# A change to a kernel

A Trainium2 kernel in raw Bass. Each change is traced through the code before it is run; then its result is given, and at the end why.

## The inputs

From the reference program:

~~~python
D_MODEL = 1024
BATCH = 1
SEQ = 512
DEPTH = 2
GRID_W = 64
CTX_LEN = 256
Q_BLOCK = 128
WINDOW = 128
ROPE_BASE = 10000.0
EPS = 1e-6
NEG_INF = -1e30
MLA_HEADS = 8
MLA_NOPE = 64
MLA_ROPE = 32
MLA_V = 64
MLA_Q_RANK = 256
MLA_KV_RANK = 256
GQA_HEADS = 8
GQA_KV_HEADS = 2
GQA_DIM = 64
WIN_HEADS = 8
WIN_KV_HEADS = 2
WIN_DIM = 64
CONV_CH = 512
CONV_K = 3
AB_MIX = MLA_HEADS * MLA_V + GQA_HEADS * GQA_DIM
AB_SPLIT = (MLA_Q_RANK, MLA_KV_RANK, MLA_ROPE,
            GQA_HEADS * GQA_DIM, GQA_KV_HEADS * GQA_DIM, GQA_KV_HEADS * GQA_DIM,
            AB_MIX)
AB_IN = sum(AB_SPLIT)
CD_MIX = WIN_HEADS * WIN_DIM + CONV_CH
CD_SPLIT = (WIN_HEADS * WIN_DIM, WIN_KV_HEADS * WIN_DIM, WIN_KV_HEADS * WIN_DIM,
            CONV_CH, CONV_CH, CONV_CH, CD_MIX)
CD_IN = sum(CD_SPLIT)
PLE_DIM = 256
HEAD_DIM = 128
MIX_WIDTH = D_MODEL
N_HEADS_A = MIX_WIDTH // (2 * HEAD_DIM)
A_QK_DIM = HEAD_DIM // 2
A_V_DIM = HEAD_DIM
N_HEADS_B = MIX_WIDTH // (2 * HEAD_DIM)
QBLK = 128
def setup_inputs(seed=0):
    out = dict(first_inputs(seed))
    for name, value in second_inputs(seed + 1).items():
        if name != "x":
            out[name + "_2"] = value
    return out
def setup_inputs(seed=0):
    import zlib
    import numpy as np
    out = dict(_drawn_inputs(seed))
    spreads = {}
    factors = {'mla_cq_gain': 8.0,
     'mla_ckv_gain': 3.149,
     'mla_q_gain': 8.0,
     'mla_k_gain': 8.0,
     'gqa_q_gain': 8.0,
     'gqa_k_gain': 8.0,
     'win_q_gain': 8.0,
     'win_k_gain': 8.0,
     'win_sink': 8.0,
     'norm_g_2': 5.91,
     'b_forget_2': 8.0,
     'qn_a_2': 8.0,
     'kn_a_2': 8.0,
     'qn_b_2': 8.0,
     'kn_b_2': 8.0,
     'lam_q1_2': 8.0,
     'lam_k1_2': 8.0,
     'lam_q2_2': 2.894,
     'subln_g_2': 8.0,
     'qn_c_2': 8.0,
     'kn_c_2': 8.0}
    for name, (base, spread) in spreads.items():
        noise = np.random.default_rng([zlib.crc32(name.encode()), seed]).standard_normal(out[name].shape)
        drawn = base * np.exp(spread * noise) if base else spread * noise
        out[name] = jnp.asarray(drawn.astype(out[name].dtype))
    for name, factor in factors.items():
        out[name] = (out[name] * factor).astype(out[name].dtype)
    return out
~~~

## The kernel

This version passes the check below. Parts that the changes do not touch are left out, as marked.

~~~python
import math
from contextlib import ExitStack
import numpy as np
import concourse.bass as bass
from concourse import mybir
F32 = mybir.dt.float32
F32R = mybir.dt.float32r
I32 = mybir.dt.int32
ACT = mybir.ActivationFunctionType
ALU = mybir.AluOpType
AX = mybir.AxisListType
P = 128
D = 1024
KT = D // P
NX, NC = 4, 2
NT = NX + NC
XT = list(range(NX))
CT = list(range(NX, NT))
ALL = XT + CT
CW = 512
RAW, SPL = 3, 2
# ... lines 22 to 54 left out
    sel = np.zeros((P, 2))
# ... lines 56 to 60 left out
        self.chunks, self.units, self.splits = [], [], 0
    def chunk(self, name, w, tiles, lhs, evac, split=True, form="row", kts=KT, slabs=2):
# ... lines 63 to 71 left out
def build(nc, io, out, known):
# ... lines 73 to 79 left out
    def to(name, key, by=1):
        s = sem(name)
        counts[name] += by
        assert (name, key) not in noted, (name, key)
        noted[name, key] = counts[name]
        return s, by
    def at(name, key):
        if known is None:
            return sem(name), 1
        return sem(name), known[name, key]
    with ctx:
        def sb(name, shape, dt=F32):
            return ctx.enter_context(nc.sbuf_tensor(name, shape, dt))
        def same_place(*tensors):
            sizes, made = [], []
            for group in tensors:
                inner = ExitStack()
                made.append([inner.enter_context(nc.sbuf_tensor(n, s, d)) for n, s, d in group])
                inner.close()
                sizes.append(sum(4 * math.prod(s[1:]) for _, s, _ in group))
            ctx.enter_context(nc.sbuf_tensor(tensors[0][0][0] + "_place", [P, max(sizes) // 4], F32))
            return [t for group in made for t in group]
        ident = sb("ident", [P, P])
# ... lines 103 to 107 left out
        mod_b = sb("mod_b", [P, 2, 24])
        modc = sb("modc", [P, 2, 24, 2])
# ... lines 110 to 116 left out
        sel = sb("sel", [P, 2])
        silu_pad = sb("silu_pad", [P, KT, 32])
# ... lines 119 to 128 left out
        row_ssq = sb("row_ssq", [P, 2, 8])
        row_rstd = sb("row_rstd", [P, 8])
# ... lines 131 to 138 left out
        ang, turns, mod_row = same_place([("ang", [P, NX, 24], F32), ("turns", [P, NX, 24], F32)], [("mod_row", [P, P], F32)])
        rx = sb("rx", [P, NT, D])
        rz = sb("rz", [P, NT, D])
        gate = sb("gate", [P, 2, D])
# ... lines 143 to 151 stand in the diff
            [("kTg", [P, 2, NT * P], F32R), ("qTl", [P, 2, NT * P], F32R), ("kTl", [P, 2, NT * P], F32R)],
            [("beside_hi", [P, KT, NT * P], F32), ("k_beside", [P, KT, NT * P], F32)],
            [("kTw", [P, KT, NT * P], F32R)])
# ... lines 155 to 170 stand in the diff
        colb, colc = buf6, buf3
        colh = cq[:, :, :].rearrange("p t n -> p (t n)")[:, 0:NX * CW].rearrange("p (c n) -> p c n", c=NX)
        colz = rz[:, 0:NX, CW:D]
        psum = ctx.enter_context(nc.psum_tensor("psum", [P, 8, 512], F32))
        psum_flat = psum[:, :, :].rearrange("p b n -> p (b n)")
        tri, ones = gate[:, 1, 0:P], gate[:, 1, P:2 * P]
        def raw_of(u):
            s_, w_ = u["id"] % RAW, u["chunk"]["width"]
# ... lines 179 to 202 left out
        ST = {}
        def stage(name, items):
            ST[name] = [plan.chunk(f"{name}{i}" if len(items) < 10 else f"{name}_{i}", *it[0], **it[1]) for i, it in enumerate(items)]
        def mod_stage(name, parts):
            stage(name, [((io["mod_w"][i][:, m * P:(m + 1) * P], [0], "silu_c", ("dve", "mod")),
# ... lines 208 to 215 stand in the diff
        wuq, wukv = io["mla_w_uq"][0], io["mla_w_ukv"][0]
        stage("up", [proj(wuq[:, 0:384], ALL, "cT0", ("act", "mq0"), kts=2), proj(wuq[:, 384:768], ALL, "cT0", ("act", "mq1"), kts=2),
                     proj(wukv[:, 0:512], ALL, "cT2", ("act", "mkv0"), kts=2), proj(wukv[:, 512:1024], ALL, "cT2", ("act", "mkv1"), kts=2)])
        mod_stage("modb", [(0, m) for m in range(16, 24)] + [(1, m) for m in range(24)])
        stage("out1", [proj(wout1[:, a:a + 512], tiles, "hT", ("dve", f"res{a // 512}")) for tiles in (XT, CT) for a in (0, 512)])
# ... lines 221 to 248 left out
                    first_bank += len(c["tiles"])
# ... lines 250 to 252 left out
        for u in plan.units:
# ... lines 254 to 256 left out
            s_ = min(range(slots), key=lambda i: -1 if latest[i] is None else latest[i]["split"])
# ... lines 258 to 280 left out
        def modulation_of(i, k, t):
            s_ = int(t in CT)
# ... lines 283 to 298 left out
        turns_at = {
# ... lines 300 to 304 left out
            ("out3", 1, 2): [("g3", 0, 2)], ("out3", 1, 3): [("g3", 2, 4)],
            ("sig3", 0, 1): [("g3", 4, 6)], ("sig3", 0, 2): [("g3", 6, 8)],
            ("in4", 0, -1): [("h4", 0, 4)], ("in4", 0, 1): [("h4", 4, 6)], ("in4", 0, 2): [("h4", 6, 8)],
            ("out4", 0, 3): [("p4", 0, 2)],
# ... lines 309 to 315 stand in the diff
            turns_at["out1", 0, u] = [("m1", 2 * u + 2, 2 * u + 4, XT)]
            turns_at["out1", 1, u] = [("m1", 2 * u + 2, 2 * u + 4, CT)]
        del turns_at["in2", 0, 2]
# ... lines 319 to 329 left out
        def groups_of(name, k0, k1, tiles=None):
            return [(k, g) for k in range(k0, k1) for g in turn[name]["groups"] if tiles is None or g == tiles]
# ... lines 332 to 334 left out
        for name in turn:
            for k in range(turn[name]["slabs"]):
                n_ = len(turn[name]["groups"])
                early = any(where[2] == -1 and item[0] == name and item[1] <= k < item[2]
                            for where, items in turns_at.items() for item in items)
                for i, g in enumerate(turn[name]["groups"]):
# ... lines 341 to 347 stand in the diff
        def units_of(name):
            if name in ("gqa", "mla"):
                return [(h, t) for h in range(8) for t in (0, 4, 1, 5, 2, 3)]
# ... lines 351 to 432 left out
        def preps_of(name):
            out_, d = [], (P if name in STACKED else DK[name])
            qT, kT, _, _ = temps(name)
# ... lines 436 to 469 left out
        def parts_of(name, p_):
            key, _, _, tiles, dst, d = p_
# ... lines 472 to 482 left out
            return ("heads_copied_v" if p_[0] in [q_[0] for q_ in prep_times(name)[-1]] else "heads_copied", (name, p_[0]))
        BEFORE = {"gqa": {("up", 2): (0, 2), ("up", 3): (2, 4)}, "win": {("in2", 5): (0, 2), ("in2", 6): (2, 3)},
                  "diff": {("in3", 7): (0, 1), ("in3", 8): (1, 2)}, "odd": {("in4", 6): (0, 1), ("in4", 7): (1, 2)}}
# ... lines 486 to 491 stand in the diff
            return [(name, p_) for name, where in BEFORE.items() if place in where
                    for p_ in prep_times(name)[-1][slice(*where[place])]]
        def next_heads(name, j):
# ... lines 495 to 527 left out
        def rope_parts(kind, view, t):
            if kind == "grid64":
                v = view.rearrange("p h (b s x) -> p h b s x", b=2, s=2)
                c_, s_ = grid64[:, 0, t], grid64[:, 1, t]
            elif kind == "grid32":
                v = view[:, :, 64:96].rearrange("p h (b s x) -> p h b s x", b=2, s=2)
                c_, s_ = grid32[:, 0, t], grid32[:, 1, t]
            else:
# ... lines 536 to 539 left out
                s_ = sin2[:, t, a:a + half_].unsqueeze(1)
# ... lines 541 to 544 left out
        def evac_of(cname, t):
            return ("evac_" + CHUNK_OF[cname]["evac"][0], (cname, t))
        def last_unit(name, h):
            return max(j for j, (a, _) in enumerate(units_of(name)) if a == h)
# ... lines 549 to 555 stand in the diff
                kind, h = ("mla", 2 * k + 1) if k < 4 else ("gqa", 2 * (k - 4) + 1)
                return [("mixed", (kind, last_unit(kind, h)))]
            if name == "m2":
                return [("mixed", ("win", last_unit("win", 2 * k + 1)))]
# ... lines 560 to 574 left out
        def ahead_of(name):
            return [u for c in ST[name] for u in c["units"]][:SPL]
# ... lines 577 to 591 left out
        def _(eng):
            def load(dst, src, name, key):
                few = name in ("load_small", "load_c")
                eng.dma_start(dst, src, allow_slow_non_contiguous=few).then_inc(*to(name, key, 16))
            def weights(u):
                c, s = u["chunk"], u["id"] % RAW
                if u["id"] >= RAW:
                    before = plan.units[u["id"] - RAW]
                    if before["split"] is None:
                        eng.wait_ge(*at("unit_used", before["id"]))
                    else:
                        eng.wait_ge(*at("split_lo", before["id"]))
                src = c["w"][u["k0"] * P:(u["k0"] + u["slabs"]) * P, :].rearrange("(k p) n -> p k n", p=P)
                load(raw_of(u), src, f"load_w{s}", u["id"])
# ... lines 606 to 610 left out
            load(cvec[0:8, :], io["c"][0].rearrange("(k p) -> k p", p=P), "load_c", 0)
            load(cvec[8:16, :], io["c_ctx"].rearrange("(k p) -> k p", p=P), "load_c", 1)
            load(ident[:, :], io["k_ident"], "load_c", 2)
# ... lines 614 to 625 stand in the diff
                      (bias_causal[:, :], io["k_bias_causal"]), (bias_window[:, :], io["k_bias_window"]),
                      (freq[:, :], io["k_freq"][0].partition_broadcast(P)),
                      (pos_i[:, :], io["positions_2"][0].rearrange("(t p) -> p t", p=P)),
                      (gain_c[:, 0, :], io["norm_g_2"][0].rearrange("(k p) -> p k", p=P)),
                      (gain_c[:, 1, :], io["norm_g_2"][1].rearrange("(k p) -> p k", p=P)),
# ... lines 631 to 638 stand in the diff
            for c in ST["in1"][1:]:
                for u in c["units"]:
                    weights(u)
# ... lines 642 to 650 left out
            for t in CT:
                eng.wait_ge(*at(*summed("out1", t, 1)))
# ... lines 653 to 680 left out
        def _(eng):
            reader = {}
            def bank_free(b):
                if b in reader:
                    eng.wait_ge(*at(*reader[b]))
            def turn_group(name, k, g):
                b = bank_of[name, k, g[0]]
                for w_ in dict.fromkeys(w_ for t in g for w_ in turn_ready(name, t, k)):
                    eng.wait_ge(*at(*w_))
                bank_free(b)
                for n_, t in enumerate(g):
                    mm = eng.transpose(psum[:, b, n_ * P:(n_ + 1) * P], turn[name]["rows"](t, k), ident[:, :])
                mm.then_inc(*to("turned", (name, k, g[0])))
                reader[b] = ("turn_lo", (name, k, g[0]))
            def product(c, operand_ready, groups_beside):
                hi, lo, slab0 = lhs_of[c["lhs"]]
                w = c["width"]
                for i, u in enumerate(c["units"]):
# ... lines 699 to 701 left out
                    groups, n_tiles = groups_beside(i), len(c["tiles"])
                    for n_, t in enumerate(c["tiles"]):
# ... lines 704 to 707 left out
                        for k in range(2):
# ... lines 709 to 720 left out
                            mm = eng.matmul(dst, a[1], ww[0], start=False, stop=last_)
                        if end:
                            reader[b] = evac_of(c["name"], t)
# ... lines 724 to 729 stand in the diff
                known_slabs = set()
                def operand_ready(slab, tiles):
                    if name == "out2" and slab == 4 and slab not in known_slabs:
                        known_slabs.add(slab)
                        eng.wait_ge(*at("conv", ("lo", 3)))
                    for k in (slab, slab + 1):
                        for g in turn[operand[name]]["groups"]:
                            if (k, g[0]) in known_slabs or (name == "out2" and k >= 4) or not set(g) & set(tiles):
                                continue
                            known_slabs.add((k, g[0]))
                            eng.wait_ge(*at("turn_lo", (operand[name], k, g[0])))
                def groups_at(ci, i):
                    return [(item[0], k, g) for item in turns_at.get((name, ci, i), []) for k, g in groups_of(*item)]
                for ci, c in enumerate(ST[name]):
                    for group in groups_at(ci, -1) if name != "in1" else ():
                        turn_group(*group)
# ... lines 746 to 766 stand in the diff
                bank_free(b)
                w_ = raw_of(u)
                for k in range(KT):
                    q = 32 * (k % 4)
                    mm = eng.matmul(psum[q:q + 32, b, 0:P], silu_pad[:, k, :], w_[:, k, :], start=k < 4, stop=k >= 4)
                mm.then_inc(*to("unit_used", u["id"]))
                reader[b] = ("mod_rows", c["name"])
            def turn_modulation(c):
# ... lines 775 to 777 left out
                eng.matmul(psum[:, b, 0:2], mod_row[:, :], sel[:, :], start=True, stop=True).then_inc(*to("mod_turned", c["name"]))
                reader[b] = evac_of(c["name"], 0)
            def spread_gate(i, s, j):
                eng.wait_ge(*at("evac_dve", (last_of_mod[i]["name"], 0)))
                bank_free(7)
                for k in range(4):
                    col = modc[:, i, 16 + 4 * j + k, s:s + 1].broadcast_to([P, P])
                    mm = eng.matmul(psum[:, 7, k * P:(k + 1) * P], col, ident[:, :], start=True, stop=True)
                mm.then_inc(*to("spread", (i, s, j)))
                reader[7] = ("spread_copied", (i, s, j))
            def keep_clock(n_):
                bank_free(6)
                for _ in range(n_):
                    mm = eng.transpose(psum[:, 6, 0:P], ident[:, :], ident[:, :])
                kept[0] += 1
                mm.then_inc(*to("clock_kept", kept[0]))
            kept = [0]
            def running_sums():
# ... lines 796 to 800 left out
                mm = eng.matmul(psum[:, 7, 16:32], ones, gates, start=True, stop=True)
# ... lines 802 to 811 left out
            def prep(name, p_):
                key, _, rows, tiles, _, d = p_
# ... lines 814 to 821 left out
                for n_, t in enumerate(tiles):
                    mm = eng.transpose(psum[0:m_, b, n_ * P:(n_ + 1) * P], rows(t), ident[:, :])
                mm.then_inc(*to("heads_turned", (name, key)))
                reader[b] = copied(name, p_)
            def attention(name):
# ... lines 827 to 835 left out
                for j in range(n_units + lag + 1):
                    if j < n_units:
# ... lines 838 to 862 left out
                        for a, b, c0 in spans:
# ... lines 864 to 867 left out
                            elif name in PARTED:
                                eng.matmul(dst, q_, ks(a, b), start=True, stop=False)
                                eng.matmul(dst, q_, kTl[0:dk, h % 2, a:b], start=False, stop=False)
                                mm = eng.matmul(dst, qTl[0:dk, h % 2, t * P:(t + 1) * P], ks(a, b), start=False, stop=True)
                            else:
                                mm = eng.matmul(dst, q_, ks(a, b), start=True, stop=name != "fox")
                            if name == "fox":
                                mm = eng.matmul(dst, fq[:, h % 2, t * P:(t + 1) * P], fk[:, h % 2, a:b], start=False, stop=True)
# ... lines 876 to 885 left out
                    if lag <= j < n_units + lag:
# ... lines 887 to 890 left out
                        for b0, b1, bk in ((0, nb0, 4), (nb0, nb, 5)):
# ... lines 892 to 894 left out
                            for b in range(b0, b1):
                                mm = eng.transpose(psum[:, bk, (b - b0) * P:(b - b0 + 1) * P], pr[:, i % 2, b * P:(b + 1) * P], ident[:, :])
                            mm.then_inc(*to("probs_turned", (name, i, int(b0 > 0))))
                            reader[bk] = ("probs_a" if b0 == 0 else "probs_b", (name, i))
                    if lag < j:
# ... lines 900 to 906 left out
                        for n_, b in enumerate(bl):
                            mm = eng.matmul(psum[:, 6, 0:dv], prT[:, i % 2, n_ * P:(n_ + 1) * P], v_rows(name, h, b),
                                            start=n_ == 0, stop=n_ == len(bl) - 1)
                        mm.then_inc(*to("product_v", (name, i)))
# ... lines 911 to 920 left out
            eng.wait_ge(*at("load_c", 3))
            eng.transpose(psum[:, 6, 0:48], mod_b_rows, ident[0:48, 0:48]).then_inc(*to("mod_b_turned", 0))
            eng.wait_ge(*at("silu_c", 0))
# ... lines 924 to 930 stand in the diff
            attention("mla")
            products("out1")
            products("in2")
# ... lines 934 to 947 left out
        def _(eng):
            def split_hi(u):
                w = u["chunk"]["width"]
                eng.wait_ge(*at(f"load_w{u['id'] % RAW}", u["id"]))
                before = slot_before(u)
                if before is not None:
                    eng.wait_ge(*at("product", before))
                eng.activation(hi_of(u)[:, :, 0:w], wraw[:, u["id"] % RAW, :, 0:w], ACT.Copy).then_inc(*to("split_hi", u["id"]))
# ... lines 956 to 979 left out
            def evacuate(c, t, n_):
                b, w, kind = c["banks"][n_], c["width"], c["evac"][1]
                eng.wait_ge(*at("product", (c["name"], t)))
                src, scale = psum[:, b, 0:w], 1.0
                if c["name"][:3] in ("in3", "in4"):
                    scale = row_rstd[:, t:t + 1]
# ... lines 986 to 995 left out
                for n2, (a, b2, dst, fn) in enumerate(parts):
                    key = (c["name"], t) if n2 == len(parts) - 1 else (c["name"], t, n2)
                    eng.activation(dst, src[:, a:b2], fn, scale=scale).then_inc(*to("evac_act", key))
            def ahead(name):
                for u in ahead_of(name):
                    split_hi(u)
            def turn_hi(name, k0, k1, tiles=None):
                tr = turn[name]
                hi, _, s0 = tr["dst"]
                for k, g in groups_of(name, k0, k1, tiles):
                    b = bank_of[name, k, g[0]]
                    if "affine" in tr:
                        eng.wait_ge(*at("turn_affine", (name, k, g[0])))
                    else:
                        eng.wait_ge(*at("turned", (name, k, g[0])))
                    scale = gain_c[:, tr["gain"], k:k + 1] if "gain" in tr else 1.0
                    eng.activation(hi[:, s0 + k, g[0] * P:(g[-1] + 1) * P], psum[:, b, 0:len(g) * P], ACT.Copy, scale=scale)\
                       .then_inc(*to("turn_hi", (name, k, g[0])))
            def products(*names, beside=None, then=None):
                done = ahead_of(names[0])
                flat = [(name, i, n_, u) for name in names for i, c in enumerate(ST[name]) for n_, u in enumerate(c["units"])]
                def evacuations(c):
                    if c["evac"][0] == "act":
# ... lines 1019 to 1024 stand in the diff
                    if u not in done:
                        split_hi(u)
                    if m > 0:
# ... lines 1028 to 1034 stand in the diff
                            prep(*what)
                    if beside is not None:
                        beside((name, i, n_))
                if then is not None:
# ... lines 1039 to 1041 left out
            def prep(name, p_):
                key, _, _, tiles, dst, d = p_
# ... lines 1044 to 1049 left out
            def square_rows(tag, tiles, halves=(0, 1)):
                for j in halves:
                    for t in tiles:
                        for w_ in rows_ready[tag](t, j):
                            eng.wait_ge(*at(*w_))
                        eng.activation(rz[:, t, j * CW:(j + 1) * CW], rx[:, t, j * CW:(j + 1) * CW], ACT.Square,
                                       accum_out=row_ssq[:, j, t:t + 1]).then_inc(*to("row_squares", (tag, j, t)))
            def attention(name):
# ... lines 1058 to 1060 left out
                for j in range(len(units) + lag):
# ... lines 1062 to 1102 left out
                    if name == "win" and r == 5 and 0 <= c < NX:
                        eng.wait_ge(*at("convolved", c))
                        eng.activation(hTh[:, 4 + c, 0:CW], colb[:, c, :], ACT.Copy).then_inc(*to("conv_hi", c))
            def mod_rows(c):
# ... lines 1107 to 1110 left out
                eng.activation(mod_row[:, :], psum[:, c["banks"][0], 0:P], ACT.Copy).then_inc(*to("mod_rows", c["name"]))
            def spread(i, s_, j):
                if (i, j) == (1, 0):
                    for j2 in range(2):
                        eng.wait_ge(*at("evac_dve", (f"out1{j2}", XT[-1])))
                eng.wait_ge(*at("spread", (i, s_, j)))
                eng.activation(gate[:, s_, j * CW:(j + 1) * CW], psum[:, 7, :], ACT.Copy).then_inc(*to("spread_copied", (i, s_, j)))
            eng.wait_ge(*at("load_c", 3))
            eng.activation(silu_tmp, cvec, ACT.Silu).then_inc(*to("silu_c", 0))
            eng.wait_ge(*at("mod_b_turned", 0))
            eng.activation(mod_b[:, :, :].rearrange("p i k -> p (i k)"), psum[:, 6, 0:48], ACT.Copy).then_inc(*to("mod_b_copied", 0))
# ... lines 1122 to 1131 stand in the diff
            loads = [0]
            def tables(where):
                if where == ("up", 2, 0):
                    exp_table()
# ... lines 1136 to 1138 left out
                eng.activation(sin2[:, :, :], turns[:, :, :], ACT.Sin).then_inc(*to("sin", 0))
# ... lines 1140 to 1154 left out
            def log_gates(where):
                if where == ("in3", 0, 3):
                    square_rows("3", XT)
                if where == ("in3", 7, 2):
                    eng.wait_ge(*at("vector", ("fabs",)))
                    eng.activation(fexp[:, :, :], fexp[:, :, :], ACT.Exp, scale=-1.0).then_inc(*to("f_exp", 0))
# ... lines 1161 to 1171 left out
        def _(eng):
            last = [None]
            def note(name, key):
                last[0] = (name, key)
                return to(name, key)
            def after_last():
                if last[0] is not None:
                    eng.wait_ge(*at(*last[0]))
            step = [0]
            def small():
                step[0] += 1
                return note("vector", ("step", step[0]))
            def first_guess(y, x):
                eng.tensor_scalar(y.bitcast(I32), x.bitcast(I32), -0.5, float(0x5F3759DF), ALU.mult, ALU.add).then_inc(*small())
            def refine(y, x, n_, name=None):
                t_ = newton[:, 0:n_]
# ... lines 1188 to 1199 left out
            def norm_stats(name, tiles):
                view, h, d, _, _, _ = norms[name]
# ... lines 1202 to 1213 left out
            def norm_scale(name, t, i):
                view, h, d, g, _, _ = norms[name]
# ... lines 1216 to 1223 left out
            def norm_rope(name, t):
                view, h, d, _, _, kind = norms[name]
                if kind is None or t not in XT:
                    return
                x1, x2, c_, s_ = rope_parts(kind, view(t), t)
                _, _, nb, hf = x1.shape
# ... lines 1230 to 1241 left out
                eng.tensor_tensor(x2, x2, t2, ALU.add).then_inc(*note("vector", ("normed", name, t)))
            def norm(name, *tiles):
                tiles = tiles or norms[name][4]
                norm_stats(name, tiles)
                for i, t in enumerate(tiles):
                    norm_scale(name, t, i)
# ... lines 1248 to 1254 stand in the diff
                eng.tensor_scalar(row_ssq[:, 0, a:b], row_ssq[:, 0, a:b], 1.0 / D, EPS, ALU.mult, ALU.add).then_inc(*small())
                inverse_root(row_rstd[:, a:b], row_ssq[:, 0, a:b], b - a, ("row_rstd", tag if a == 0 else tag + "c"))
            def scaled_rows(tag, tiles):
                after_last()
                for t in tiles:
                    eng.tensor_scalar(rz[:, t, :], rx[:, t, :], row_rstd[:, t:t + 1], None, ALU.mult)\
                       .then_inc(*note("vector", ("rows", tag, t)))
            def turn_lo(name, k0, k1, tiles=None):
                tr = turn[name]
                hi, lo, s0 = tr["dst"]
                todo = groups_of(name, k0, k1, tiles)
                def affine(k, g):
                    b = bank_of[name, k, g[0]]
                    eng.wait_ge(*at("turned", (name, k, g[0])))
                    sc, sh = tr["affine"](k, g[0])
                    part = psum[:, b, 0:len(g) * P]
                    eng.tensor_scalar(part, part, sc, sh, ALU.mult, ALU.add).then_inc(*note("turn_affine", (name, k, g[0])))
                if "affine" in tr:
                    after_last()
                    affine(*todo[0])
                for n_, (k, g) in enumerate(todo):
                    b = bank_of[name, k, g[0]]
                    if "affine" in tr and n_ + 1 < len(todo):
                        affine(*todo[n_ + 1])
                    cols = slice(g[0] * P, (g[-1] + 1) * P)
                    eng.wait_ge(*at("turn_hi", (name, k, g[0])))
                    out_, x, h_ = lo[:, s0 + k, cols], psum[:, b, 0:len(g) * P], f32(hi[:, s0 + k, cols])
                    if "gain" in tr:
                        eng.scalar_tensor_tensor(out=out_, in0=x, scalar=gain_c[:, tr["gain"], k:k + 1], in1=h_,
                                                 op0=ALU.mult, op1=ALU.subtract).then_inc(*note("turn_lo", (name, k, g[0])))
                    else:
                        eng.tensor_tensor(out_, x, h_, ALU.subtract).then_inc(*note("turn_lo", (name, k, g[0])))
# ... lines 1287 to 1314 left out
            def products(name, ci=None):
                for i, c in enumerate(ST[name]):
                    if ci is not None and i != ci:
                        continue
                    for u in range(-1, len(c["units"])):
                        for tr in turns_at.get((name, i, u), []):
                            turn_lo(*tr)
                    if c["evac"][0] == "dve":
                        for m, t in enumerate(c["tiles"]):
                            evacuate(c, t, m)
# ... lines 1325 to 1354 left out
            def attention(name, beside=lambda j: None):
# ... lines 1356 to 1361 left out
                for j in range(len(units) + lag + 1):
# ... lines 1363 to 1388 left out
                    if lag < j:
# ... lines 1390 to 1400 left out
                        if name == "diff":
                            dst = buf6[:, t, (h // 2) * P:(h // 2 + 1) * P]
                            if h % 2 == 0:
                                eng.tensor_scalar(dst, o, ri, None, ALU.mult).then_inc(*note("mixed", (name, i)))
                            else:
                                eng.scalar_tensor_tensor(out=dst, in0=o, scalar=ri, in1=dst, op0=ALU.mult, op1=ALU.add)\
                                   .then_inc(*note("mixed", (name, i)))
                        else:
                            c0 = {"gqa": 512 + h * 64, "mla": h * 64, "win": h * 64, "fox": 512 + h * P, "odd": h * P}[name]
                            dst = rz[:, t, c0:c0 + DV[name]]
                            eng.scalar_tensor_tensor(out=dst, in0=o, scalar=ri, in1=dst, op0=ALU.mult, op1=ALU.mult)\
                               .then_inc(*note("mixed", (name, i)))
# ... lines 1413 to 1415 left out
                    for what in next_heads(name, j):
                        first_head(*what)
                    beside(j)
# ... lines 1419 to 1432 stand in the diff
            for t in XT:
                eng.tensor_scalar(ang[:, t, :], freq[:, :], pos_f[:, t:t + 1], None, ALU.mult).then_inc(*small())
            after_last()
            eng.tensor_scalar(turns[:, :, :], ang[:, :, :], 1.0 / (2 * math.pi), MAGIC, ALU.mult, ALU.add).then_inc(*small())
            after_last()
            eng.tensor_scalar(turns[:, :, :], turns[:, :, :], MAGIC, None, ALU.subtract).then_inc(*small())
            for part in TWO_PI_PARTS:
                after_last()
                eng.scalar_tensor_tensor(out=ang[:, :, :], in0=turns[:, :, :], scalar=-part, in1=ang[:, :, :],
                                         op0=ALU.mult, op1=ALU.add).then_inc(*small())
            lim = float(np.nextafter(np.float32(math.pi), np.float32(0)))
            after_last()
            eng.tensor_scalar(turns[:, :, :], ang[:, :, :], lim, -lim, ALU.min, ALU.max).then_inc(*small())
            after_last()
            eng.tensor_scalar(ang[:, :, :], ang[:, :, :], math.pi / 2, None, ALU.add).then_inc(*small())
# ... lines 1448 to 1450 left out
            eng.tensor_tensor(ang[:, :, :], ang[:, :, :], cos2[:, :, :], ALU.add).then_inc(*small())
            after_last()
            eng.tensor_scalar(ang[:, :, :], ang[:, :, :], lim, -lim, ALU.min, ALU.max).then_inc(*note("vector", ("cos_arg",)))
            for i in range(2):
                after_last()
                eng.tensor_tensor_reduce(squares[:, 0:64], lamv[:, 2 * i, :], lamv[:, 2 * i + 1, :], 1.0, 0.0, ALU.mult, ALU.add,
                                         lam2[:, i:i + 1]).then_inc(*note("vector", ("lam2", i)))
# ... lines 1458 to 1482 left out
            def reduce_heads(n_, t):
                _, h, d, _, _, _ = norms[n_]
# ... lines 1485 to 1582 left out
            def ahead(name):
                for u in ahead_of(name):
                    split_lo(u)
            last = [None]
            def note(name, key):
                last[0] = (name, key)
                return to(name, key)
            def after_last():
                if last[0] is not None:
                    eng.wait_ge(*at(*last[0]))
            step = [0]
            def small():
                step[0] += 1
                return note("gpsimd", ("step", step[0]))
# ... lines 1597 to 1673 left out
                for t in c["tiles"][::2]:
# ... lines 1675 to 1690 left out
            def products(*names, then=()):
                flat = [(name, i, u) for name in names for i, c in enumerate(ST[name]) for u in c["units"]]
                done, sums = ahead_of(names[0]), []
                for m, (name, i, u) in enumerate(flat):
                    if (name, i, u["k0"]) in REPEAT:
                        repeat_keys(REPEAT[name, i, u["k0"]])
                    if u not in done:
                        split_lo(u)
                    while sums and sums[0][0] <= m:
                        add_rows(*sums.pop(0)[1])
                    if u is u["chunk"]["units"][-1] and name in ("out1", "out2", "ple3", "ple4") and sums_on_gpsimd(name, u["chunk"]["tiles"][0], i):
                        sums.append((m + 2, (name, u["chunk"], i)))
                for n_, u in enumerate(then):
                    if n_ == 1:
                        while sums:
                            add_rows(*sums.pop(0)[1])
                    split_lo(u)
                for _, what in sums:
                    add_rows(*what)
# ... lines 1710 to 1740 left out
    for _ in range(2):
        nc = bacc.Bacc("TRN2", target_bir_lowering=False, num_devices=1)
        io = {n: nc.dram_tensor(n + "_in", a.shape, mybir.dt.from_np(a.dtype), kind="ExternalInput").ap()
              for n, a in arrays.items()}
# ... lines 1745 to 1748 left out
~~~

## The check

Each version is built for the chip and then run in the instruction-level simulator with its race detector on. The run must end, and the outputs must be finite and agree with the reference within bounds. A version can fail by a data race, a semaphore race, a deadlock, NaN or inf, wrong values, a read of memory that it has not written, or a refusal by the build. The simulator fills memory that was never written with NaN and refuses most reads of bytes that still belong to an earlier tile.

## Change 1, to the kernel above

~~~diff
--- before.py
+++ after.py
@@ -143,9 +143,8 @@
         squares = sb("squares", [P, 768])
         lamv = squares[:, 64:320].rearrange("p (a n) -> p a n", a=4)
         mod_b_rows, cvec, silu_tmp = squares[0:48, 384:512], squares[0:16, 512:640], squares[0:16, 640:768]
-        hTh, hTl, mod_w0, h2h, buf4, h2l, buf5, cTh, cTl, mla_q, k_twice, kTg, qTl, kTl, _, k_beside, kTw = same_place(
+        hTh, hTl, h2h, buf4, h2l, buf5, cTh, cTl, mla_q, k_twice, kTg, qTl, kTl, _, k_beside, kTw = same_place(
             [("hTh", [P, KT, NT * P], F32R), ("hTl", [P, KT, NT * P], F32R)],
-            [("mod_w0", [P, 6, 2048], F32)],
             [("h2h", [P, KT, CW], F32R), ("buf4", [P, NX, CW], F32), ("h2l", [P, KT, CW], F32R), ("buf5", [P, NX, CW], F32)],
             [("cTh", [P, 4, NT * P], F32R), ("cTl", [P, 4, NT * P], F32R), ("mla_q", [P, NT, 768], F32),
              ("k_twice", [P, NT, 2 * P], F32)],
@@ -155,16 +154,17 @@
         wraw = sb("wraw", [P, RAW, 2, CW])
         whi = sb("whi", [P, SPL, 2, CW], F32R)
         wlo = sb("wlo", [P, SPL, 2, CW], F32R)
-        qTh, kTh, pr1, prT1, qT2, kT2, pr2, prT2, fq, fk, qTs, kTs, mod_w6, whi_third, wlo_third = same_place(
+        qTh, kTh, pr1, prT1, qT2, kT2, pr2, prT2, fq, fk, qTs, kTs, mod_w_even, whi_third, wlo_third = same_place(
             [("qTh", [P, 2, NT * P], F32R), ("kTh", [P, 2, NT * P], F32R)] + [(n_, [P, 2, NT * P], F32) for n_ in ("pr1", "prT1")],
             [(n_, [P, 2, NX * P], F32) for n_ in ("qT2", "kT2", "pr2", "prT2")] + [("fq", [2, 2, CW], F32), ("fk", [2, 2, CW], F32)],
             [(n_, [P, 2, NT * P], F32R) for n_ in ("qTs", "kTs")],
-            [("mod_w6", [P, 2, 2048], F32)],
+            [("mod_w_even", [P, KT, CW], F32)],
             [("whi_third", [P, 2, CW], F32R), ("wlo_third", [P, 2, CW], F32R)])
-        cq, gq, kr, buf0, buf1, buf2, pTh, pTl = same_place(
+        cq, gq, kr, buf0, buf1, buf2, pTh, pTl, mod_w_odd = same_place(
             [("cq", [P, NT, CW], F32), ("gq", [P, NT, 768], F32), ("kr", [P, NT, 32], F32)],
             [("buf0", [P, NX, CW], F32), ("buf1", [P, NX, CW], F32), ("buf2", [P, NX, CW], F32)],
-            [("pTh", [P, 2, CW], F32R), ("pTl", [P, 2, CW], F32R)])
+            [("pTh", [P, 2, CW], F32R), ("pTl", [P, 2, CW], F32R)],
+            [("mod_w_odd", [P, KT, CW], F32)])
         mla_k = rx[:, :, :].rearrange("p t n -> p (t n)")[:, 0:NT * 768].rearrange("p (t n) -> p t n", t=NT)
         buf3 = rx[:, NX:NT, :].rearrange("p a b -> p (a b)").rearrange("p (t n) -> p t n", t=NX)
         buf6 = rz[:, NX:NT, :].rearrange("p a b -> p (a b)").rearrange("p (t n) -> p t n", t=NX)
@@ -208,8 +208,8 @@
                           dict(split=False, slabs=KT)) for i, m in parts])
             for c, (i, m) in zip(ST[name], parts):
                 c["layer"], c["tile"], c["banks"] = i, m, [7]
-        def mod_w(k):
-            return mod_w0[:, k, :] if k < 6 else mod_w6[:, k - 6, :]
+        def mod_w(piece):
+            return (mod_w_even, mod_w_odd)[piece % 2]
         def proj(w, tiles, lhs, evac, **k):
             return (w, tiles, lhs, evac), k
         stage("in1", [proj(win1[:, a:b], ALL, "hT", ("act", (a, b))) for a, b in ((0, 512), (512, 1024), (1024, 1536), (1536, 2048), (2048, 2336))])
@@ -309,7 +309,11 @@
             ("out4", 1, 2): [("g4", 0, 2)], ("out4", 1, 3): [("g4", 2, 4)],
             ("sig4", 0, 1): [("g4", 4, 6)], ("sig4", 0, 2): [("g4", 6, 8)],
         }
-        for name, t_ in (("in1", "h1"), ("out1", "m1"), ("in2", "h2"), ("out3", "m3"), ("out4", "m4")):
+        turns_at["in1", 0, -1] = [("h1", 0, 2, XT)]
+        turns_at["in1", 0, 0] = [("h1", 0, 2, CT), ("h1", 2, 4, XT), ("h1", 2, 4, CT)]
+        for u in range(1, 3):
+            turns_at["in1", 0, u] = [("h1", 2 * u + 2, 2 * u + 4, XT), ("h1", 2 * u + 2, 2 * u + 4, CT)]
+        for name, t_ in (("out1", "m1"), ("in2", "h2"), ("out3", "m3"), ("out4", "m4")):
             for u in range(-1 if t_[0] == "h" else 0, 3):
                 turns_at[name, 0, u] = [(t_, 2 * u + 2, 2 * u + 4, XT) if t_ == "h2" else (t_, 2 * u + 2, 2 * u + 4)]
         for u in range(3):
@@ -341,7 +345,7 @@
                     if name[0] == "m" and k < 2:
                         bank_of[name, k, g[0]] = 7
                         continue
-                    if name == "h2":
+                    if name in ("h1", "h2"):
                         bank_of[name, k, g[0]] = 6 + k % 2
                         continue
                     bank_of[name, k, g[0]] = (6, 7, 4, 5)[(k * n_ + i) % 4] if early else 6 + (k * n_ + i) % 2
@@ -486,6 +490,7 @@
         LEADS = {("mla", 40): ("out1", 0), ("mla", 43): ("out1", 1), ("win", 2): ("out2", 0), ("win", 3): ("out2", 1),
                  ("fox", 2): ("out3", 0), ("fox", 3): ("out3", 1), ("odd", 2): ("out4", 0), ("odd", 3): ("out4", 1)}
         BEHIND = {"gqa": "mla", "diff": "fox"}
+        FIRST_PIECES = {("in1", 0, 1): 2, ("in1", 0, 2): 3}
         SQUARES = {("out1", 1, 2): (XT, (0,)), ("out1", 2, 2): (XT, (1,))}
         REPEAT = {("up", 2, 0): "gqa", ("in2", 4, 0): "win"}
         def first_heads(place):
@@ -549,7 +554,7 @@
         def turn_ready(name, t, k):
             half_ = k // 4
             if name in ("h1", "h2"):
-                return [("vector", ("rows", name[1], t))]
+                return [("rows_act" if (name, t) == ("h1", XT[-1]) else "vector", ("rows", name[1], t))]
             if name == "c":
                 return [("vector", ("normed", "cq" if k < 2 else "ckv", t))]
             if name == "m1":
@@ -614,12 +619,23 @@
             load(mod_b_rows, io["mod_b"].rearrange("i (k p) -> (i k) p", p=P), "load_c", 3)
             x_ = io["x"][0].rearrange("(t p) n -> p t n", p=P)
             ctx_ = io["ctx"][0].rearrange("(t p) n -> p t n", p=P)
+            load(sel[:, :], io["k_sel"], "load_sel", 0)
+            def modulation_piece(p):
+                if p >= 2:
+                    eng.wait_ge(*at("first_mod", p - 2))
+                w_ = io["mod_w"][0][:, 0:2 * D].rearrange("(k p) (s n) -> p k s n", p=P, s=2)
+                for h in range(2):
+                    for s_ in range(2):
+                        load(mod_w(p)[:, 4 * h:4 * h + 4, s_ * 2 * P:(s_ + 1) * 2 * P],
+                             w_[:, 4 * h:4 * h + 4, s_, 2 * p * P:(2 * p + 2) * P], f"load_m{p}{h}", s_)
+            first_units = ST["in1"][0]["units"]
+            modulation_piece(0)
             load(rx[:, 0:2, :], x_[:, 0:2, :], "load_x0", 0)
             load(rx[:, 2:4, :], x_[:, 2:4, :], "load_x2", 0)
             load(rx[:, NX:NT, :], ctx_, "load_x4", 0)
-            for k in range(KT):
-                load(mod_w(k), io["mod_w"][0][k * P:(k + 1) * P, 0:2048], f"load_m{k}", 0)
-            load(sel[:, :], io["k_sel"], "load_sel", 0)
+            for p in range(1, 4):
+                weights(first_units[p - 1])
+                modulation_piece(p)
             small = [(gain(n_), io[n_][0].partition_broadcast(P)) for n_ in gain_at if n_ not in ("qn_c_2", "kn_c_2")]
             small += [(grid64[:, :, :, :, :].rearrange("p a b c d -> p (a b c d)"), io["k_grid64"]),
                       (grid32[:, :, :, :, :].rearrange("p a b c d -> p (a b c d)"), io["k_grid32"]),
@@ -631,8 +647,7 @@
                       (conv_w[:, :, :], io["conv_w"][0].rearrange("j (c p) -> p j c", p=P)),
                       (sink[:, :], io["win_sink"][0].partition_broadcast(P))]
             small += [(lamv[:, i, :], io[n_][0].partition_broadcast(P)) for i, n_ in enumerate(("lam_q1_2", "lam_k1_2", "lam_q2_2", "lam_k2_2"))]
-            for u in ST["in1"][0]["units"]:
-                weights(u)
+            weights(first_units[3])
             for i, (dst, src) in enumerate(small):
                 load(dst, src, "load_small", i)
             nsmall[0] = len(small)
@@ -724,6 +739,9 @@
                             mm.then_inc(*to("product", (c["name"], t)))
                         elif n_ == n_tiles - 1:
                             mm.then_inc(*to("product", ("unit", u["id"])))
+                        if c is ST["in1"][0]:
+                            beside_first(i, n_)
+                            continue
                         for group in groups[n_:n_ + 1] if n_ < n_tiles - 1 else groups[n_:]:
                             turn_group(*group)
             def products(name):
@@ -746,21 +764,35 @@
                     for what in first_heads((name, ci)):
                         prep(*what)
                     product(c, operand_ready, lambda i, ci=ci: groups_at(ci, i))
-            def first_modulation():
+            def first_modulation(p):
+                b = 4 if p < 2 else 7
+                bank_free(b)
                 for k in range(KT):
-                    if k == KT - 1:
-                        for group in groups_of("h1", 0, 2):
-                            turn_group("h1", *group)
-                    eng.wait_ge(*at(f"load_m{k}", 0))
+                    if k % 4 == 0:
+                        eng.wait_ge(*at(f"load_m{p}{k // 4}", 1))
                     for m in range(4):
-                        mm = eng.matmul(psum[32 * m:32 * m + 32, 0, :], silu_pad[:, k, :], mod_w(k)[:, m * CW:(m + 1) * CW],
+                        mm = eng.matmul(psum[32 * m:32 * m + 32, b, 0:P], silu_pad[:, k, :], mod_w(p)[:, k, m * P:(m + 1) * P],
                                         start=k == 0, stop=k == KT - 1)
-                mm.then_inc(*to("first_mod", 0))
-                eng.wait_ge(*at("first_rows", 0))
-                for f in range(4):
-                    mm = eng.transpose(psum[:, 1, f * P:(f + 1) * P], gate[:, 0, f * P:(f + 1) * P], ident[:, :])
-                mm.then_inc(*to("first_turned", 0))
-                reader[0], reader[1] = ("first_rows", 0), ("first_modc", 0)
+                mm.then_inc(*to("first_mod", p))
+                reader[b] = ("first_rows", p)
+            def turn_first(p):
+                b = 5 if p < 2 else 6
+                eng.wait_ge(*at("first_rows", p))
+                bank_free(b)
+                eng.transpose(psum[:, b, 0:P], gate[:, 0, p * P:(p + 1) * P], ident[:, :]).then_inc(*to("first_turned", p))
+                reader[b] = ("first_modc", p)
+            def beside_first(i, n_):
+                turns = [("h1", k, g) for item in turns_at.get(("in1", 0, i), []) for k, g in groups_of(*item)]
+                if i == 0:
+                    places = {1: turns[0:1], 2: turns[1:2], 3: turns[2:3], 4: turns[3:4], 5: turns[4:]}
+                else:
+                    places = {2: turns[0:1], 3: turns[1:2], 4: turns[2:3], 5: turns[3:4]}
+                    if n_ == 0 and i < 3:
+                        first_modulation(i + 1)
+                    if n_ == 1 and i < 3:
+                        turn_first(i + 1)
+                for group in places.get(n_, ()):
+                    turn_group(*group)
             def modulation_unit(c):
                 b, u = c["banks"][0], c["units"][0]
                 eng.wait_ge(*at(f"load_w{u['id'] % RAW}", u["id"]))
@@ -924,7 +956,12 @@
             eng.transpose(psum[:, 7, 0:16], silu_tmp, ident[0:16, 0:16]).then_inc(*to("c_turned", 0))
             reader[6], reader[7] = ("mod_b_copied", 0), ("c_copied", 0)
             eng.wait_ge(*at("c_copied", 0))
-            first_modulation()
+            first_modulation(0)
+            turn_first(0)
+            for group in groups_of("h1", 0, 2, XT):
+                turn_group("h1", *group)
+            first_modulation(1)
+            turn_first(1)
             products("in1")
             products("up")
             attention("gqa")
@@ -1019,6 +1056,8 @@
                         for m, t in enumerate(c["tiles"]):
                             evacuate(c, t, m)
                 def turns(*where):
+                    if where in FIRST_PIECES:
+                        first_rows(FIRST_PIECES[where])
                     for tr in turns_at.get(where, []):
                         turn_hi(*tr)
                 for m, (name, i, n_, u) in enumerate(flat):
@@ -1028,7 +1067,7 @@
                         turns(*flat[m - 1][:3])
                         if n_ == 0:
                             evacuations(flat[m - 1][3]["chunk"])
-                    if i == n_ == 0:
+                    if i == n_ == 0 and name != "in1":
                         turns(name, 0, -1)
                     if n_ == 0:
                         for what in first_heads((name, i)):
@@ -1122,10 +1161,19 @@
             eng.wait_ge(*at("silu_zero", 0))
             eng.wait_ge(*at("c_turned", 0))
             eng.activation(silu_pad[:, :, 0:2], psum[:, 7, 0:16].rearrange("p (s k) -> p k s", s=2), ACT.Copy).then_inc(*to("c_copied", 0))
-            square_rows("1", ALL, (0, 1))
-            eng.wait_ge(*at("first_mod", 0))
-            eng.activation(gate[:, 0, 0:CW], psum[:, 0, :], ACT.Copy).then_inc(*to("first_rows", 0))
-            ahead("in1")
+            def first_rows(p):
+                eng.wait_ge(*at("first_mod", p))
+                eng.activation(gate[:, 0, p * P:(p + 1) * P], psum[:, 4 if p < 2 else 7, 0:P], ACT.Copy).then_inc(*to("first_rows", p))
+            first_rows(0)
+            square_rows("1", XT, (0,))
+            eng.wait_ge(*at("vector", ("row_rstd", "1")))
+            eng.activation(rz[:, XT[-1], :], rx[:, XT[-1], :], ACT.Copy, scale=row_rstd[:, XT[-1]:XT[-1] + 1])\
+               .then_inc(*to("rows_act", ("rows", "1", XT[-1])))
+            split_hi(ahead_of("in1")[0])
+            square_rows("1", CT, (0,))
+            turn_hi("h1", 0, 2, XT)
+            first_rows(1)
+            split_hi(ahead_of("in1")[1])
             def exp_table():
                 loads[0] += 1
                 eng.activation(esink[:, :], sink[:, 0:4], ACT.Exp).then_inc(*to("exp_table", loads[0]))
@@ -1248,7 +1296,7 @@
                     norm_rope(name, t)
             def row_stats(tag, tiles):
                 a, b = tiles[0], tiles[-1] + 1
-                eng.wait_ge(*at("row_squares", (tag, 1, b - 1)))
+                eng.wait_ge(*at("row_squares", (tag, 0 if tag == "1" else 1, b - 1)))
                 after_last()
                 eng.tensor_tensor(row_ssq[:, 0, a:b], row_ssq[:, 0, a:b], row_ssq[:, 1, a:b], ALU.add).then_inc(*small())
                 after_last()
@@ -1419,14 +1467,32 @@
             eng.wait_ge(*at("mod_b_copied", 0))
             for i in range(2):
                 eng.tensor_scalar(mod_b[:, i, 8:16], mod_b[:, i, 8:16], 1.0, None, ALU.add).then_inc(*small())
-            row_stats("1", ALL)
-            scaled_rows("1", ALL)
-            eng.wait_ge(*at("first_turned", 0))
-            eng.tensor_tensor(modc[:, 0, 0:16, :].rearrange("p (m f) s -> p m f s", m=4),
-                              psum[:, 1, :].rearrange("p (f m r) -> p m f r", f=4, m=4)[:, :, :, 0:2],
-                              mod_b[:, 0, 0:16].rearrange("p (m f) -> p m f", m=4).unsqueeze(3).broadcast_to([P, 4, 4, 2]),
-                              ALU.add).then_inc(*note("first_modc", 0))
-            products("in1", 0)
+            def second_halves(tiles):
+                for t in tiles:
+                    eng.wait_ge(*at(f"load_x{t // 2 * 2}", 0))
+                    after_last()
+                    x = rx[:, t, CW:D]
+                    eng.tensor_tensor_reduce(rz[:, t, CW:D], x, x, 1.0, 0.0, ALU.mult, ALU.add, row_ssq[:, 1, t:t + 1]).then_inc(*small())
+            def first_columns(p):
+                eng.wait_ge(*at("first_turned", p))
+                eng.tensor_tensor(modc[:, 0, 0:16, :].rearrange("p (s k) r -> p s k r", s=2)[:, :, 2 * p:2 * p + 2, :],
+                                  psum[:, 5 if p < 2 else 6, 0:P].rearrange("p (s i r) -> p s i r", s=2, i=2)[:, :, :, 0:2],
+                                  mod_b[:, 0, 0:16].rearrange("p (s k) -> p s k", s=2)[:, :, 2 * p:2 * p + 2].unsqueeze(3).broadcast_to([P, 2, 2, 2]),
+                                  ALU.add).then_inc(*note("first_modc", p))
+            first_columns(0)
+            second_halves(XT)
+            row_stats("1", XT)
+            scaled_rows("1", XT[:-1])
+            second_halves(CT)
+            turn_lo("h1", 0, 2, XT)
+            first_columns(1)
+            row_stats("1", CT)
+            scaled_rows("1", CT)
+            for u in range(3):
+                if u > 0:
+                    first_columns(u + 1)
+                for tr in turns_at["in1", 0, u]:
+                    turn_lo(*tr)
             eng.wait_ge(*at("load_small", nsmall[0] - 1))
             eng.tensor_copy(pos_f[:, :], pos_i[:, :]).then_inc(*small())
             after_last()
~~~

### Trace

1. Inventory, in diff order.
- `mod_w0` leaves the hTh place. `mod_w6` becomes `mod_w_even`, `[P, KT, CW]`, over qTh. `mod_w_odd` joins the cq place. `mod_w(piece)` picks by parity.
- `turns_at` for in1 is split by XT and CT. h1 banks become `6 + k % 2`.
- `FIRST_PIECES` is new. `turn_ready` for h1, tile 3, becomes `rows_act`.
- Sync loads four pieces on `load_m{p}{h}`, with the weights of units 0 to 3 between and after them.
- PE: `first_modulation(p)` in bank 4 or 7, `turn_first(p)` in bank 5 or 6, and `beside_first`.
- ACT: `first_rows(p)`, first-half squares, and a scaled copy of row tile 3.
- DVE: `second_halves`, `first_columns(p)`, split statistics, and the turn_lo calls written out.

2. Space. hTh plus hTl is 2 * 8 * 768 * 4 = 48 KiB, equal to the removed `mod_w0` (6 * 8 KiB). Each new piece is 16 KiB. The cq place is already 12 + 18 + 0.75 KiB, and qTh plus its three companions is 24 KiB. Nothing grows.

3. Piece layout. Columns are `s_ * 2P` plus two slabs, so m = 2s + i. PE writes quadrant m with 32 rows, and ACT copies 128 by 128. The transpose gives column 32m + r, which `"p (s i r)"` with s=2, i=2 reads, keeping r 0 and 1. The destination `modc[:, 0, 0:16, :]` as (s k), slice 2p:2p+2, is [P,2,2,2]. The mod_b operand broadcasts to the same shape. For p = 3 the columns are k = 6, 7 and 14, 15. Only one tensor input is in PSUM. Shapes and values agree.

4. Piece semaphores. Each `load_m{p}{h}` gets two DMAs, 32 in all, and PE waits for key 1, the full 32. Piece 2 overwrites piece 0 after `first_mod` 0, and piece 3 overwrites piece 1 after `first_mod` 1. No partial count is met.

5. Can mod_w_odd be overwritten by the evacuation into cq? `first_modulation(3)` is issued in unit 2 at n_ = 0. The evacuation waits on `product` of (in10, t), incremented in unit 3. Matmuls complete in program order, so the last read precedes the write.

6. Can whi_third reach mod_w_even while piece 2 is live? The slot choice uses `slots`, whose definition is left out. The printed lines do not decide it.

7. Startup cycle. PE: first_mod 0, turn_first(0) waiting on first_rows 0, h1 k=0 and 1 for XT in banks 6 and 7, then first_mod 1. ACT: first_rows(0), XT squares, row_rstd "1", the row-3 copy, split_hi, CT squares, turn_hi for XT, first_rows(1). DVE: first_columns(0), second halves, stats, rows 0 to 2, CT halves, turn_lo for XT, first_columns(1). Each wait points to an earlier position of its peer. `row_stats("1", XT)` has a = 0, so the name `("row_rstd", "1")` exists.

8. Row tile 3. The ACT copy writes rz tile 3 over its own first-half square and DVE's second-half square. Its wait on row_rstd follows DVE's wait on row_squares and its `after_last()`, so both earlier writes are finished. PE then waits on `rows_act` for t = 3 and on vector rows for 0 to 2.

9. Unit 0 on PE. Places: n_=1 (0,CT), n_=2 (1,CT), n_=3 (2,XT), n_=4 (3,XT), n_=5 (2,CT) and (3,CT). Tile 4 needs turn_lo of (0,CT) and (1,CT), both turned earlier. DVE's lookahead `affine(1, CT)` needs only n_=2. Bank 6 for (2,XT) needs turn_lo (0,CT), which ACT serves through `turns(*flat[m - 1][:3])` at m = 1, with u1 already split.

10. Unit 1, the middle trip. first_modulation(2) takes bank 7 after turn_lo (3,CT). ACT reaches first_rows(2) at m = 2, after split_hi(u2), which needs at most unit 0's product. turn_first(2) takes bank 6, and (4,XT) waits for first_modc 2. Then (5,XT) waits for first_rows 2. Unit 2 repeats this with k = 6, 7. Unit 3 has no turns. No wait closes a ring.

11. Sync. `weights(first_units[3])` waits for split_lo of unit 0 before the small loads. The head of the gpsimd stream is left out, but unit 0's raw load is issued well before, so nothing printed blocks it.

12. What orders the new DVE instructions against their DVE neighbours? `second_halves` has `after_last()`, `row_stats` has it, and turn_lo starts with it before reading modc. `first_columns` has none. At p = 0 the stream is:
- `tensor_scalar(mod_b[:, 0, 8:16], ...)` with `small()`
- `tensor_scalar(mod_b[:, 1, 8:16], ...)` with `small()`
- `wait_ge(first_turned 0)`
- `tensor_tensor(... mod_b[:, 0, 0:16] ...)`.
The last reads bytes 8:16 that the first wrote, on the same engine.

13. Does first_turned 0 carry those writes? It comes from PE's transpose, which follows first_rows 0 on ACT, then first_mod 0, then c_copied and the piece loads. ACT's printed waits are load_c, mod_b_turned, silu_zero and c_turned. The mod_b additions themselves wait for `mod_b_copied` and increment only the `small()` count on "vector", which nobody in that chain waits for. So no path exists.

14. Was the edge present before? The removed lines called `row_stats("1", ALL)` first, whose `after_last()` waited past the mod_b additions. The move to the front drops that wait. The Trainium skill's VectorE page says DRAIN does not make a same-engine read-after-write safe and that a semaphore is needed. It also says one intervening DVE op removed the staleness when measured, and the i = 1 addition stands between. Values may therefore come out right, yet no semaphore orders the pair, and the printed DVE code puts `after_last()` before such reads.

15. The later calls, p = 1 to 3, read mod_b after many waited steps, so only p = 0 is exposed.

16. Weighing. Banks, shapes, aliases and ring waits hold as far as printed. The unordered pair on mod_b stands on every schedule. The doubt is whether the detector accepts an engine's own order with one instruction between. The hidden slot count would add a fault of the same kind. The forecast is a data race at `first_columns(0)`.

Verdict before the run: it fails with a data race (chance of passing: 40 in 100).

### Result

The version failed with a data race.

~~~text
RaceCondition: Single-core race (core 0)
READ(mod_b) without proper synchronization with prior op WRITE(mod_b) which is DVE instruction #1, but this READ is only synchronized with DVE instructions through #0.
Prior Instruction I-14288 : DVE TensorScalarPtr wait:S[mod_b_copied]>=1 out=[dt.float32@mod_b_set+8:[[48, 128], [1, 8]]] in=[dt.float32@mod_b_set+8:[[48, 128], [1, 8]], 1] op0=AluOpType.add reverse0=False op1=AluOpType.bypass reverse1=False apply_transpose=False is_tensor_scalar_addr=False is_scalar_tensor_tensor=False is_tensor_tensor_scan=False negate_second_output=False  update:S[vector]++1
Current Instruction I-14291 : DVE TensorTensor wait:S[first_turned]>=1 out=[dt.float32@modc_set:[[96, 128], [16, 2], [1, 4]]] in=[dt.float32@psum_set+2560:[[4096, 128], [32, 4], [1, 2]], dt.float32@mod_b_set:[[48, 128], [8, 2], [1, 2], [0, 2]]] op=AluOpType.add  update:S[first_modc]++1
~~~

## Trying a fix

Steps 12 to 14 found this fault. I-14288, DVE instruction #1, is the addition on `mod_b[:, 0, 8:16]`; I-14291 is `first_columns(0)`, reading `mod_b` and synchronized only through #0. The removed early `row_stats` supplied the missing wait; `after_last()` inside `first_columns` must replace it.

~~~diff
--- before.py
+++ after.py
@@ -1476,4 +1476,5 @@
             def first_columns(p):
                 eng.wait_ge(*at("first_turned", p))
+                after_last()
                 eng.tensor_tensor(modc[:, 0, 0:16, :].rearrange("p (s k) r -> p s k r", s=2)[:, :, 2 * p:2 * p + 2, :],
                                   psum[:, 5 if p < 2 else 6, 0:P].rearrange("p (s i r) -> p s i r", s=2, i=2)[:, :, :, 0:2],
~~~

At p = 0 the last note is the second `mod_b` addition, so the wait on "vector" counts both additions. Later calls wait only for an earlier instruction of the same engine, so no ring of waits arises, and no count or space changes. The remaining risk is a hidden fault after this one: step 6's `whi_third` over `mod_w_even`, whose slot choice rests on left-out lines. A pass is more likely than not. Chance of passing: 72 in 100.

The patched version passed the check.

The run confirms the cause; the patched version was not run on a chip. The patch cures the fault. In the calls for p = 1 to 3 the wait adds order that `mod_b` does not need, since step 15 holds. "`after_last()` inside `first_columns` must replace it" is too strong: an `after_last()` before `first_columns(0)` would order the same pair.

## Why change 1 failed

A DVE read of bytes that an earlier DVE instruction wrote, with no explicit drain between, needs a semaphore path from that write; the message shows that the checker requires it. Before the change, the `after_last()` in `row_stats("1", ALL)` gave it. The Trainium skill's VectorE page agrees that the DRAIN after every DVE op is no protection, but one intervening DVE op was enough when measured. One intervenes here, so harm on a chip is unlikely.

The trace in hindsight. The forecast was right. Steps 12 to 14 decided it.

One detail is false: step 12 says that the read takes "bytes 8:16". These are fp32 columns, and with p = 0 the read takes columns 0, 1, 8 and 9, of which the i = 0 addition wrote 8 and 9. The overlap remains, so the conclusion stands.

Step 13 rested on printed waits alone, with parts of the ACT stream left out; the message confirms it. Step 16 doubted whether the detector accepts engine order with one instruction between; it does not. Step 6 left open whether `whi_third` can reach `mod_w_even`, since the definition of `slots` is not printed. The patched version keeps that layout and passed, so the simulator found no fault there.

To carry over. When a change moves a DVE instruction ahead of a helper that contained `after_last()`, list what that wait ordered, and check that the moved read still has a semaphore path from each earlier DVE write of its operands, here `mod_b` beside `first_turned`.
